# A change to a kernel

A Trainium2 kernel in raw Bass. Each change is traced through the code before it is run; then its result is given, and at the end why.

## The inputs

From the reference program:

~~~python
D_MODEL = 1024
BATCH = 1
SEQ = 128
DEPTH = 2
DEC_BATCH = 1
DEC_SEQ = 512
PAST_LEN = 128
GRID_W = 64
HEAD_DIM = 64
A_HEADS = 8
A_KV_HEADS = 2
WINDOW = 128
ATTN_BLOCK = 128
B_HEADS = 4
CONV_W = 5
GDN_CHUNK = 64
C_HEADS = 4
HGRN_CHUNK = 64
D_A = A_HEADS * HEAD_DIM
D_KV = A_KV_HEADS * HEAD_DIM
D_B = B_HEADS * HEAD_DIM
D_C = C_HEADS * HEAD_DIM
D_MIX = D_A + D_B + D_C
D_IN = (D_A + 2 * D_KV) + (4 * D_B + 4 * B_HEADS) + 5 * D_C
D_FF = 2816
N_EXPERTS = 8
TOP_K = 2
EXPERT_FF = 1024
ROPE_THETA = 10000.0
NORM_EPS = 1e-5
MASK_VALUE = -1e30
TINY = 1e-30
F32 = jnp.float32
kernel_name = 'hybrid_flow_backbone_step'
~~~

The reference program's inputs, by name, type and shape:

~~~text
x_prompt: float32 [1, 128, 1024]
x_sample: float32 [1, 512, 1024]
cache_k: float32 [1, 2, 128, 2, 64]
cache_v: float32 [1, 2, 128, 2, 64]
state_gdn: float32 [1, 2, 2, 4, 64, 64]
state_hgrn: float32 [1, 2, 2, 4, 64, 64]
c: float32 [1, 1024]
c_ctx: float32 [1024]
w_mod: float32 [2, 1024, 6144]
b_mod: float32 [2, 6144]
w_in: float32 [2, 1024, 3088]
conv_w: float32 [2, 5, 768]
attn_sink: float32 [2, 8]
gdn_a_log: float32 [2, 2, 4]
gdn_dt_bias: float32 [2, 2, 4]
gdn_norm_w: float32 [2, 64]
hgrn_lb: float32 [2, 2, 256]
hgrn_norm_w: float32 [2, 64]
w_out: float32 [2, 1024, 1024]
ln_g: float32 [2, 2, 1024]
ln_b: float32 [2, 2, 1024]
ffn_w1: float32 [1, 1024, 2816]
ffn_w3: float32 [1, 1024, 2816]
ffn_w2: float32 [1, 2816, 1024]
moe_router: float32 [1, 1024, 8]
moe_router_b: float32 [1, 8]
moe_w1: float32 [1, 8, 1024, 1024]
moe_w3: float32 [1, 8, 1024, 1024]
moe_w2: float32 [1, 8, 1024, 1024]
~~~

## The kernel

This version passes the check below. Parts that the changes do not touch are left out, as marked.

~~~python
from contextlib import ExitStack
import numpy as np
import concourse.bass as bass
from concourse import mybir
ALU = mybir.AluOpType
ACT = mybir.ActivationFunctionType
F32 = mybir.dt.float32
F16 = mybir.dt.float16
AX_X = mybir.AxisListType.X
P = 128
D = 1024
KT = D // P
LAT = 512
CTX = 128
NT = LAT + CTX
TT = NT // P
DEPTH = 2
HD = 64
D_IN = 3088
D_FF = 2816
NE = 8
EFF = 1024
CONV = 5
PADW = NT + 6
CVW = NT + 2
SLAB = 256
LEV = 7
SLOTS = 4
ALPHA = (2.0 * DEPTH) ** 0.25
ATT_SCALE = HD ** -0.5
WS = 1024.0
IWS = 1.0 / WS
OFF_BA, OFF_F, OFF_I, OFF_QC, OFF_GC, OFF_GB, OFF_B, OFF_KV = 1792, 1808, 2320, 2576, 2832, 1536, 768, 512
_WIDTH = [("ident", P), ("mean", 1), ("blk", P), ("rot", P), ("hg", 2 * 8 * P),
          ("mk", 2 * 8 * P), ("rev", 2 * P), ("am", 5 * P), ("tie", 64), ("cos", LAT), ("sin", LAT)]
CONST_AT = {}
# ... lines 37 to 40 left out
NCONST = _at
NRES = CONST_AT["cos"][0]
def constant_table():
    t = np.zeros((P, NCONST), np.float32)
    def put(name, a):
        o, w = CONST_AT[name]
        t[:, o:o + w] = np.asarray(a, np.float32).reshape(P, w)
# ... lines 48 to 65 left out
    hg = np.zeros((P, 8, P))
# ... lines 67 to 79 left out
    before = np.where(b >= a, 0.0, -1e30)
    after = np.where(b <= a, 0.0, -1e30)
# ... lines 82 to 84 left out
    return t
def chunk(d, n):
    return 4 if n == 4 else (n if d == 0 else 3 - n)
def cv_col(c):
    return c * P + (2 if c == 4 else 0)
def mod_pieces(x):
    return (2 * x, 2 * x + 1)
def mod_piece(i):
    return (0, i + 8) if i < 16 else (1, i - 16)
def mod_job(x):
    if x.startswith("*mp"):
        l, i = mod_piece(int(x[3:]))
        return f"{l}.mp{i}"
    l, i = mod_piece(4 * int(x[3:]))
    return f"{l}.mt{i // 4}"
def psum_plan():
    names = [f"xt{t}" for t in range(TT)] + ["par"]
    for i in range(8):
        names += [f"0.mp{i}"] + ([f"0.mt{i // 4}"] if i % 4 == 3 else [])
    loops = {}
    for l in range(DEPTH):
        j = [f"q{t}" for t in range(4)] + ["ka", "va"] + [f"b{t}" for t in range(6)]
        j += ["gb0", "gb1", "ba", "f0a", "f0b", "f1a", "f1b", "ia", "ib", "qc0", "qc1", "gc0", "gc1", "kout", "ckt"]
        j += [f"rot{t}" for t in range(5)]
        units = [f"{n}_{t}" for n in range(5) for t in range(4)]
        for x in range(len(units) + 1):
            if x < len(units):
                j.append("S" + units[x])
            if x >= 1:
                if l == 0:
                    j += ["*mp" + str(i) for i in mod_pieces(x - 1)]
                j += ["T" + units[x - 1], "O" + units[x - 1]]
                if l == 0 and x % 2 == 0:
                    j.append("*mt" + str(x // 2 - 1))
        j += [f"l2{t}" for t in range(4)] + [f"kv{t}" for t in range(TT)] + ["gate"]
        for n in range(5):
            j += [f"grow{n}", f"brow{n}", f"G{n}", f"KQ{n}"]
# ... lines 122 to 182 left out
def release(l, what):
    if what.startswith("wo"):
        return f"{l}.wo{2 * int(what[2]) + 1}"
    return f"{l}." + {"qa0": "q1", "qa1": "q3", "kv": "va", "b0": "b1", "b1": "b3", "b2": "b5",
                      "gb": "gb1", "ba": "ba", "f0": "f0b", "f1": "f1b", "i": "ib", "qc": "qc1", "gc": "gc1"}[what]
def backbone_kernel(nc, x_prompt, x_sample, cache_k, cache_v, state_gdn, state_hgrn, c, c_ctx, w_mod, b_mod, w_in,
# ... lines 189 to 191 left out
    PS, PS_BASE = psum_plan()
    WP, WP_BASE, WNAMES, SPLIT, SPLIT_BASE = weight_plan()
    SLABS = [D_FF // SLAB, NE * EFF // SLAB]
    A_BASE = [0, 2 * SLABS[0]]
    ES = EFF // SLAB
    ctx = ExitStack()
    with ctx:
        def sb(name, shape):
            return ctx.enter_context(nc.sbuf_tensor(name, shape, F32))
        def sem(name):
            return ctx.enter_context(nc.semaphore(name))
        const = sb("const", [P, NRES])
        xT = sb("xT", [P, KT, NT])
        hTf = sb("hT", [P, KT * NT])
        arena = sb("arena", [P, KT * NT + 5 * NT])
        extra = sb("extra", [P, 2560])
        wbuf = sb("wbuf", [P, 3, 2048])
        PADN, CVN = 6 * PADW, 6 * CVW
        mix = sb("mix", [P, PADN + CVN + 6 * NT + TT * 768])
        va = sb("va", [P, TT, P])
        cachek = sb("cachek", [P, P])
# ... lines 213 to 217 left out
        SG = sb("SG", [P, 4, P])
        SH = sb("SH", [P, 4, P])
# ... lines 220 to 223 left out
        dtb = sb("dtb", [P, DEPTH * 8])
        lbt = sb("lbt", [P, 512])
        siluc = sb("siluc", [P, 16])
        small = sb("small", [P, 2, 16])
        eps = sb("eps", [P, 2])
        wr = sb("wr", [P, KT, NE])
        brr = sb("brr", [P, NE])
        ebl = sb("ebl", [P, 4])
        modrow = sb("modrow", [P, 1024])
        wr16 = sb("wr16", [P, KT * NE])
        ps = ctx.enter_context(nc.psum_tensor("ps", [P, SLOTS, 1024], F32))
        def mem(t, at, *shape):
            v = t[:, at:at + int(np.prod(shape))]
            if len(shape) == 2:
                return v.rearrange("p (a b) -> p a b", a=shape[0])
            if len(shape) == 3:
                return v.rearrange("p (a b c) -> p a b c", a=shape[0], b=shape[1])
            return v
        def cst(name, *shape):
            o, w = CONST_AT[name]
            return mem(const, o, *(shape + (w // int(np.prod(shape)),)))
        def parts(v, *shape):
            h = v.bitcast(F16)
            n = int(np.prod(shape))
            return [h[:, i * n:(i + 1) * n].rearrange("p (a b) -> p a b", a=shape[0]) for i in range(2)]
        ident, blk, rot, am, tie = (cst(n) for n in ("ident", "blk", "rot", "am", "tie"))
        hT = mem(hTf, 0, KT, NT)
# ... lines 251 to 254 left out
        hg, mk, rev = cst("hg", 2, 8), cst("mk", 2, 8), cst("rev", 2)
# ... lines 256 to 266 left out
        lf = mem(mix, PADN + CVN + 6 * NT, TT, 512)
# ... lines 268 to 277 left out
        SPLIT_IN = [mem(arena, 2048 * i, 2048) for i in range(2)]
        SPLIT_OUT = [mem(mix, 2048 * i, 2048) for i in range(2)]
        FFN_AT = PADN + CVN + 6 * NT + TT * 768 - 3 * 2048
        SPLIT_FFN = [mem(mix, FFN_AT + 2048 * i, 2048) for i in range(3)]
        assert rt + 815 <= FFN_AT
        o2 = parts(mem(arena, 3200, KT * NT), KT, NT)
        cosT, sinT = mem(arena, 4096, LAT), mem(arena, 4096 + LAT, LAT)
        rtmp = mem(extra, 0, LAT)
        yacc = mem(arena, 0, KT, NT)
        xin = mem(arena, 0, TT, D)
        qk = mem(arena, KT * NT, 5, NT)
        a_s = [mem(arena, 1024 * i, 2, 512) for i in range(2)]
        a_pT = [mem(arena, 2048 + 1024 * i, 2, 512) for i in range(2)]
        lf2 = mem(arena, 0, TT * 512)
        sqb = mem(arena, 0, 4, CVW)
        rsb = [mem(arena, 4 * CVW + CVW * i, CVW) for i in range(2)]
        osq = mem(arena, 0, 4, NT)
        orb = [mem(arena, 4 * NT, NT), mem(extra, 0, NT)]
        EG, DM, LT, T_, Tt, Wb, AT = [mem(arena, 1024 * i, 8, P) for i in range(7)]
        vb = mem(arena, 7168, 8, HD)
        kbg = mem(arena, 7680, 8, HD)
        CS = [mem(extra, 1024 * i, 8, P) for i in range(2)]
        vnew = mem(extra, 2048, 8, HD)
        Eb = [mem(arena, 1024 * i, 8, P) for i in range(2)]
        QE = [mem(arena, 2048 + 896 * i, 7, P) for i in range(2)]
        KE = [mem(arena, 3840 + 896 * i, 7, P) for i in range(2)]
        PM = mem(arena, 5632, 8, P)
        AH = mem(arena, 6656, 8, P)
        QB = mem(arena, 7680, 4, P)
        KK = mem(extra, 0, 2, 256)
        KTt = mem(extra, 512, 4, P)
        KD = mem(extra, 1024, 2, 256)
        RV = mem(extra, 1536, 2, 256)
        lbrow = mem(extra, 0, 2, 512)
        rows = mem(extra, 1024, 3, P)
        LA, BETA, ZA, SP, BG, EGL, GC, EGC = (gates[:, i] for i in range(8))
        w_full = [sem(f"w_full{i}") for i in range(3)]
        ps_full = [sem(f"ps_full{i}") for i in range(SLOTS)]
        ps_free = [sem(f"ps_free{i}") for i in range(SLOTS)]
        sg = {n: sem(n) for n in (
            "act_chain dve_chain pool_chain "
            "tab_in x_in rope_in cache_in state_in out_done yt_out rows_clear s_clear w_hi w_lo wr_hi wr_ready "
            "w_scaled mod_ready x_ready hi_ready oa_hi oa_lo om_hi om_lo a_hi a_lo "
            "siluc_ready lb_in lb_exp h_ready pad_zero conv_done conv_silu rope_ready sm_in sm_exp prob_ready "
            "f_in f_ln lf_ready l2_sq l2_r l2_ready ab_in ab_exp la_ready g_ready "
            "eg_ready dm_in dm_exp vk_ready cs_ready t_ready "
            "kk_exp kk_ready kd_ready qe_ready ke_ready ah_ready o_zero o_sq r_ready o_ready "
            "z_ready sq_ready rstd_ready xn_ready v_in v_exp comb_ready g_comb").split()}
        OUTS = 16 * 6
        block = ctx.enter_context(nc.Block())
        class Lane:
            def __init__(self, eng, chain):
                self.eng, self.chain, self.made, self.took = eng, chain, {}, {}
            def do(self, ins, to=None):
                s = to or self.chain
                self.made[s] = self.made.get(s, 0) + 1
                ins.then_inc(sg[s], 1)
                self.eng.wait_ge(sg[s], self.made[s])
            def need(self, s, n=1):
                self.took[s] = self.took.get(s, 0) + n
                self.eng.wait_ge(sg[s], self.took[s])
            def full(self, job):
                slot, turn = PS[job]
                self.eng.wait_ge(ps_full[slot], turn + 1)
                return ps[:, slot]
            def free(self, ins, job):
                slot, turn = PS[job]
                ins.then_inc(ps_free[slot], 1)
                self.eng.wait_ge(ps_free[slot], turn + 1)
            def done(self, job):
                slot, turn = PS[job]
                self.eng.wait_ge(ps_free[slot], turn + 1)
        def wpiece(slot, n=256):
            return wbuf[:, slot, 0:8 * n].rearrange("p (k n) -> p k n", k=KT)
        IN_PIECES = ["qa0", "qa1", "kv", "b0", "b1", "b2", "gb", "ba", "f0", "f1", "i", "qc", "gc"]
        OUT_PIECES = ["wo0", "wo1", "wo2", "wo3"]
        def split_of(what):
            if what in IN_PIECES:
                i = IN_PIECES.index(what)
                return SPLIT_IN[i % 2], (16 if what == "ba" else 256), (IN_PIECES[i - 2] if i >= 2 else None)
            i = OUT_PIECES.index(what)
            return SPLIT_OUT[i % 2], 256, (OUT_PIECES[i - 2] if i >= 2 else None)
        def split_parts(what):
            region, n, _ = split_of(what)
            return parts(region[:, 0:KT * n], KT, n)
        def heads_of(state, f):
            return state.rearrange("d (r f) k v -> f k (d r) v", f=2)[f]
        def diag(S, f):
            return S[f * HD:(f + 1) * HD, :, f * HD:(f + 1) * HD]
        def per_half(v, f):
            return v[:, 4 * f:4 * f + 4].rearrange("p (d r) i -> p d r i", d=2)
        def per_dir(v, d):
            return v.rearrange("p (f e r) i -> p f e r i", f=2, e=2)[:, :, d]
        def gate_of(v, d, c):
            return v[:, d, 4 * c:4 * c + 4].rearrange("p (r f) -> p f r", r=2)
        def last_row(d):
            return P - 1 if d == 0 else 0
        xo = [(x_sample, t * P) for t in range(4)] + [(x_prompt, 0)]
        yo = [(y_sample, t * P) for t in range(4)] + [(y_prompt, 0)]
        groups = ((0, 0, LAT), (1, LAT, NT))
        def window(n):
            if n == 4:
                return None, 0, P, LAT, None
            if n == 0:
                return 2 * P, 0, 3 * P, 0, 2 * P
            return 0, P, (4 if n < 3 else 3) * P, (n - 1) * P, 0
        units = [(n, t) for n in range(5) for t in range(4)]
        @block.sync
        def _(sp):
# ... lines 387 to 391 left out
            def freed(slot):
                if last[slot] is None:
                    return
                l, what = last[slot]
                if what == "ffn":
                    sp.wait_ge(sg["w_lo"], SPLIT_BASE[l] + 3 * (SLABS[l] - 1) + slot + 1)
                elif what.startswith("mod"):
                    bank, turn = PS[f"{l}.mp{what[3:]}"]
                    sp.wait_ge(ps_full[bank], turn + 1)
                else:
                    sp.wait_ge(sg["w_lo"], SPLIT[f"{l}.{what}"] + 1)
            def fetch(name):
# ... lines 404 to 408 left out
                def cols(w, off, n):
                    return w[l].rearrange("(k p) n -> p k n", p=P)[:, :, off:off + n]
# ... lines 411 to 428 left out
                for o, i in parts:
                    sp.dma_start(o, i).then_inc(w_full[slot], 64 // len(parts))
            def slab(l, w1, w3, w2, i):
                for slot, src, dst in ((0, w1, wpiece(0)), (1, w3, wpiece(1)),
                                       (2, w2, wbuf[:, 2, :].rearrange("p (t n) -> p t n", t=2))):
                    sp.wait_ge(sg["w_lo"], i * 3 + (SPLIT_BASE[l] + slot - 2))
                    sp.dma_start(dst, src).then_inc(w_full[slot], 64)
# ... lines 436 to 463 left out
            L = Lane(sp, None)
# ... lines 465 to 471 left out
        def _(pool):
            L = Lane(pool, "pool_chain")
# ... lines 474 to 479 left out
            def lower(l, what):
                L.need("w_hi")
                _, n, _ = split_of(what)
                L.do(g.tensor_tensor(split_parts(what)[1], wpiece(WP[f"{l}.{what}"][0], n), split_parts(what)[0],
                                     ALU.subtract), "w_lo")
            for l in range(DEPTH):
# ... lines 486 to 488 left out
                if l:
                    pool.wait_ge(sg["out_done"], OUTS * l)
                pool.dma_start(mem(arena, 4096, 2 * LAT), table[:, NRES:NCONST]).then_inc(sg["rope_in"], 16)
                pool.dma_start(cachek[:, :], cache_k[0, l].rearrange("t g d -> t (g d)")).then_inc(sg["cache_in"], 16)
                pool.dma_start(cachev[:, :], cache_v[0, l].rearrange("t g d -> t (g d)")).then_inc(sg["cache_in"], 16)
                L.do(g.memset(mem(mix, 0, PADN), 0.0), "pad_zero")
# ... lines 495 to 530 left out
                                                 mk[:, :, v].unsqueeze(2).broadcast_to([P, 2, 2, P]), ALU.mult),
                                 "cs_ready" if f else None)
                L.done(f"{l}.gs4")
                for n in range(5):
                    L.done(f"{l}.hk{n}")
                    L.do(g.tensor_tensor(KD, KK, RV, ALU.mult), "kd_ready")
                    for x in range(4):
                        L.done(f"{l}.E{n}_{x}")
                        if x >= 2:
                            L.done(f"{l}.P{n}_{x - 2}_1")
                        L.do(g.tensor_tensor(KE[x % 2], Eb[x % 2][:, 0:7, :],
                                             KTt[:, x].unsqueeze(1).broadcast_to([P, 7, P]), ALU.mult), "ke_ready")
                    L.done(f"{l}.hs{n}")
                for S, dst in ((SG, new_sg), (SH, new_sh)):
                    for f in range(2):
                        pool.dma_start(heads_of(dst[0, l], f), diag(S, f)).then_inc(sg["out_done"], 16)
                L.do(g.tensor_tensor(osq, hT[:, 4:8, :], hT[:, 4:8, :], ALU.mult), "o_sq")
                L.need("oa_hi")
                L.do(g.tensor_tensor(o2[1][:, 0:4, :], hT[:, 0:4, :], o2[0][:, 0:4, :], ALU.subtract), "oa_lo")
                for what in OUT_PIECES:
                    lower(l, what)
                base, sbase = PS_BASE[l], SPLIT_BASE[l]
                def slab(i, e, i0):
                    for j in range(3):
                        pool.wait_ge(sg["w_hi"], i * 3 + (sbase + j + 1 + 3 * i0))
                        v = parts(SPLIT_FFN[j], KT, 256)
                        g.tensor_tensor(v[1], wpiece(j), v[0], ALU.subtract).then_inc(sg["w_lo"], 1)
                    if l % 2:
                        for t in range(2):
                            pool.wait_ge(ps_free[t], i * 3 + (base[t] + 1 + 3 * i0))
                            g.tensor_tensor(gbuf[:, t], gbuf[:, t], combB[:, e], ALU.mult).then_inc(sg["g_comb"], 1)
                    for t in range(2):
                        pool.wait_ge(sg["a_hi"], i * 2 + (A_BASE[l] + t + 1 + 2 * i0))
                        g.tensor_tensor(a2[1][:, t], gbuf[:, t], a2[0][:, t], ALU.subtract).then_inc(sg["a_lo"], 1)
                for e in range(NE if l % 2 else 1):
                    with pool.Fori(0, ES if l % 2 else SLABS[0]) as s:
# ... lines 567 to 570 left out
        def _(act):
            L = Lane(act, "act_chain")
            a = nc.scalar
            def copy(dst, src, job=None, scale=1.0):
                ins = a.activation(dst, src, ACT.Copy, scale=scale)
                L.free(ins, job) if job else L.do(ins)
            def upper(l, what):
                slot, turn = WP[f"{l}.{what}"]
                _, n, before = split_of(what)
                act.wait_ge(w_full[slot], 64 * (turn + 1))
                L.do(a.activation(wpiece(slot, n), wpiece(slot, n), ACT.Copy, scale=WS))
                if before:
                    L.full(release(l, before))
                L.do(a.activation(split_parts(what)[0], wpiece(slot, n), ACT.Copy), "w_hi")
            def upper_h(l, shift, scale, each):
                for k in range(KT):
                    if each:
                        L.need("x_ready")
                    for g_, a0, a1 in groups:
                        L.do(a.activation(h2[0][:, k, a0:a1], xT[:, k, a0:a1], ACT.Identity,
                                          scale=modT[:, l, scale + k, g_:g_ + 1], bias=modT[:, l, shift + k, g_:g_ + 1]),
                             "hi_ready" if g_ else None)
            def mod_row(l, i):
                j = f"{l}.mp{i}"
                copy(modrow[0:2, (i % 4) * 256:(i % 4 + 1) * 256], L.full(j)[0:2, 0:256], j)
# ... lines 596 to 625 left out
            for l in range(DEPTH):
                J = lambda name: f"{l}.{name}"
# ... lines 628 to 657 left out
                for t in range(2):
                    copy(qc[:, t, :], L.full(J(f"qc{t}"))[:, 0:NT], J(f"qc{t}"), IWS)
                for t in range(2):
                    L.free(a.activation(gbc[:, 2 + t, :], L.full(J(f"gc{t}"))[:, 0:NT], ACT.Silu, scale=IWS), J(f"gc{t}"))
                L.need("conv_done")
                L.do(a.activation(cv, cv, ACT.Silu), "conv_silu")
                copy(koutb[:, :], L.full(J("kout"))[:, 0:P], J("kout"))
                copy(cachekT[:, :], L.full(J("ckt"))[:, 0:P], J("ckt"))
                def exps(x):
                    n, t = units[x]
                    w = window(n)[2]
                    sm = small[:, x % 2]
                    L.need("sm_in")
                    for f in range(2):
                        L.do(a.activation(a_s[x % 2][:, f, 0:w], a_s[x % 2][:, f, 0:w], ACT.Exp, bias=sm[:, 2 + f:3 + f],
                                          accum_out=sm[:, 4 + f:5 + f]))
                    L.do(a.activation(sm[:, 6:8], sm[:, 6:8], ACT.Exp), "sm_exp")
                exps(0)
                for x, (n, t) in enumerate(units):
                    if x + 1 < len(units):
                        exps(x + 1)
                    if l == 0:
                        for i in mod_pieces(x):
                            mod_row(*mod_piece(i))
                    w = window(n)[2]
                    j = J(f"T{n}_{t}")
                    copy(a_pT[x % 2][:, :, 0:w], L.full(j).rearrange("p (f w) -> p f w", f=2)[:, :, 0:w], j)
                    j = J(f"O{n}_{t}")
                    copy(hT[:, t, n * P:(n + 1) * P], L.full(j)[:, 0:P], j)
                L.need("f_in")
                L.do(a.activation(lfd, lfd, ACT.Ln))
                L.do(a.activation(lf2, lf2, ACT.Ln), "f_ln")
                L.need("ab_in")
                L.do(a.activation(BETA, BETA, ACT.Exp, scale=-1.0))
                L.do(a.activation(SP, SP, ACT.Exp, scale=-1.0))
                L.do(a.activation(SP, SP, ACT.Ln, bias=1.0), "ab_exp")
                for t in range(4):
                    if t >= 2:
# ... lines 696 to 707 left out
                for n in range(5):
                    if n:
                        L.done(J(f"gs{n - 1}"))
                    s = L.full(J(f"grow{n}"))
                    L.do(a.activation(EG, s.rearrange("p (m i) -> p m i", m=8), ACT.Exp), "eg_ready")
                    L.need("dm_in")
                    L.do(a.activation(DM, DM, ACT.Exp), "dm_exp")
                    for v in range(1, LEV):
                        j = J(f"W{n}_{v}")
                        copy(Wb, L.full(j).rearrange("p (m i) -> p m i", m=8), j)
                    s = L.full(J(f"uw{n}"))
                    copy(u_b, s[:, 0:512].rearrange("p (m i) -> p m i", m=8))
                    copy(wT_b, s[:, 512:1024].rearrange("p (m i) -> p m i", m=4), J(f"uw{n}"))
                L.done(J("gs4"))
                for n in range(5):
                    if n:
                        L.done(J(f"hs{n - 1}"))
                    for d in range(2):
                        L.do(a.activation(KK[:, d], lf[:, chunk(d, n), d * 256:(d + 1) * 256], ACT.Exp),
                             "kk_exp" if d else None)
                    s = L.full(J(f"hk{n}"))
                    copy(KTt, s[:, 0:512].rearrange("p (m i) -> p m i", m=4))
                    L.free(a.activation(RV, s[:, 512:1024].rearrange("p (m i) -> p m i", m=2), ACT.Exp), J(f"hk{n}"))
                    for x in range(4):
                        if x >= 2:
                            L.done(J(f"P{n}_{x - 2}_1"))
                        j = J(f"E{n}_{x}")
                        L.free(a.activation(Eb[x % 2], L.full(j).rearrange("p (m i) -> p m i", m=8), ACT.Exp), j)
                L.done(J("hs4"))
                L.do(a.activation(o2[0][:, 0:4, :], hT[:, 0:4, :], ACT.Copy), "oa_hi")
                for t in range(4):
                    if t >= 2:
                        L.need("o_ready")
                    j = J(f"rs{t}")
                    L.free(a.activation(orb[t % 2], L.full(j)[:, 0:NT], ACT.Ln, scale=1.0 / HD, bias=eps[:, 0:1]), j)
                    L.do(a.activation(orb[t % 2], orb[t % 2], ACT.Exp, scale=-0.5), "r_ready")
                for t in range(4):
                    if t >= 2:
# ... lines 746 to 749 left out
                def norm(i):
                    L.done(J(f"mean{i}"))
                    L.do(a.activation(hT[:, :, :], xT[:, :, :], ACT.Square), "sq_ready")
                    j = J(f"var{i}")
                    L.free(a.activation(rstd, L.full(j)[:, 0:NT], ACT.Ln, bias=eps[:, 0:1]), j)
                    L.do(a.activation(rstd, rstd, ACT.Exp, scale=-0.5), "rstd_ready")
# ... lines 756 to 765 left out
                def slab(i):
                    for j, (bank, k) in enumerate(((1, -2), (3, -2), (3, 0))):
                        act.wait_ge(w_full[j], i * 64 + 64 * (WP_BASE[l][j] + 1))
                        a.activation(wpiece(j), wpiece(j), ACT.Copy, scale=WS).then_inc(sg["w_scaled"], 1)
                        act.wait_ge(sg["w_scaled"], i * 3 + (3 * A_BASE[l] // 2 + j + 1))
                        act.wait_ge(ps_full[bank], i * 3 + (base[bank] + k))
                        a.activation(parts(SPLIT_FFN[j], KT, 256)[0], wpiece(j), ACT.Copy).then_inc(sg["w_hi"], 1)
                    for t in range(2):
                        act.wait_ge(ps_full[t], i * 3 + (base[t] + 1))
                        a.activation(gbuf[:, t], ps[:, t, 0:NT], ACT.Silu, scale=IWS).then_inc(ps_free[t], 1)
                    for t in range(2):
                        act.wait_ge(ps_free[2 + t], i * 3 + (base[2 + t] + 1))
                        a.activation(a2[0][:, t], gbuf[:, t], ACT.Copy).then_inc(sg["a_hi"], 1)
                    act.wait_ge(sg["a_lo"], i * 2 + (A_BASE[l] + 2))
                if l % 2 == 0:
# ... lines 781 to 814 left out
        def _(dve):
            L = Lane(dve, "dve_chain")
            v_ = nc.vector
            def tt(o, x, y, op, to=None, job=None):
                ins = v_.tensor_tensor(o, x, y, op)
                L.free(ins, job) if job else L.do(ins, to)
            def ts(o, x, s1, op0, s2=None, op1=ALU.bypass, to=None, job=None):
                ins = v_.tensor_scalar(o, x, s1, s2, op0, op1)
                L.free(ins, job) if job else L.do(ins, to)
            def stt(o, x, s, y, op0, op1, to=None, job=None):
                ins = v_.scalar_tensor_tensor(out=o, in0=x, scalar=s, in1=y, op0=op0, op1=op1)
                L.free(ins, job) if job else L.do(ins, to)
# ... lines 827 to 838 left out
            def modulate(l, shift, scale):
                for k in range(KT):
                    for g, a0, a1 in groups:
                        ts(htmp[:, a0:a1], xT[:, k, a0:a1], modT[:, l, scale + k, g:g + 1], ALU.mult,
                           modT[:, l, shift + k, g:g + 1], ALU.add)
                    L.need("hi_ready")
                    tt(h2[1][:, k, :], htmp, h2[0][:, k, :], ALU.subtract, to="h_ready")
                ts(xT[:, :, :], xT[:, :, :], ALPHA, ALU.mult)
            def norm(l, i):
                j = f"{l}.mean{i}"
                tt(xT[:, :, :], xT[:, :, :], L.full(j)[:, 0:NT].unsqueeze(1).broadcast_to([P, KT, NT]), ALU.subtract, job=j)
                L.need("rstd_ready")
                tt(xT[:, :, :], xT[:, :, :], rstd.unsqueeze(1).broadcast_to([P, KT, NT]), ALU.mult)
                for k in range(KT):
                    at = P + (l * 2 + i - 1) * KT + k
                    ts(xT[:, k, :], xT[:, k, :], par[:, at:at + 1], ALU.mult, par[:, 32 + at:33 + at], ALU.add,
                       to="xn_ready" if (l, i) == (DEPTH - 1, 2) else "x_ready")
            def mod_chunk(l, c):
                j = f"{l}.mt{c}"
                M = modT[:, l, 8 * c:8 * c + 8, :]
                s = L.full(j)[:, 0:16].rearrange("p (t g) -> p t g", g=2)
                b = par[:, 48 * l + 8 * c:48 * l + 8 * c + 8].unsqueeze(2).broadcast_to([P, 8, 2])
                tt(M, s, b, ALU.add, job=j)
                if c % 3 == 1:
                    ts(M, M, 1.0, ALU.add, to="mod_ready" if (l, c) == (0, 1) else None)
                if c % 3 == 2:
                    ts(M, M, IWS, ALU.mult)
            mod_chunk(0, 0)
            mod_chunk(0, 1)
            for l in range(DEPTH):
                J = lambda name: f"{l}.{name}"
# ... lines 870 to 890 left out
                def scores(x):
                    n, t = units[x]
                    _, _, w, _, m0 = window(n)
                    sm, S = small[:, x % 2], a_s[x % 2][:, :, 0:w]
                    j = J(f"S{n}_{t}")
                    s = L.full(j).rearrange("p (f w) -> p f w", f=2)[:, :, 0:w]
                    if n == 4:
                        ts(S, s, ATT_SCALE, ALU.mult, job=j)
                    else:
                        stt(S, s, ATT_SCALE, am[:, m0:m0 + w].unsqueeze(1).broadcast_to([P, 2, w]), ALU.mult, ALU.add, job=j)
                    L.do(v_.tensor_reduce(sm[:, 0:2], S, AX_X, ALU.max))
                    snk = sink[:, l * 8 + t:l * 8 + t + 5:4]
                    tt(sm[:, 0:2], sm[:, 0:2], snk, ALU.max)
                    ts(sm[:, 2:4], sm[:, 0:2], -1.0, ALU.mult)
                    tt(sm[:, 6:8], snk, sm[:, 0:2], ALU.subtract, to="sm_in")
                def divide(x):
                    w = window(units[x][0])[2]
                    sm, S = small[:, x % 2], a_s[x % 2]
                    L.need("sm_exp")
                    tt(sm[:, 8:10], sm[:, 4:6], sm[:, 6:8], ALU.add)
                    L.do(v_.reciprocal(sm[:, 10:12], sm[:, 8:10]))
                    for f in range(2):
                        ts(S[:, f, 0:w], S[:, f, 0:w], sm[:, 10 + f:11 + f], ALU.mult, to="prob_ready" if f else None)
                scores(0)
                for x in range(len(units)):
                    if x + 1 < len(units):
                        scores(x + 1)
                    divide(x)
                    if l == 0 and x % 2:
                        lm, i = mod_piece(2 * (x - 1))
                        mod_chunk(lm, i // 4)
                L.done(J("O4_3"))
# ... lines 923 to 935 left out
                def by_head(v):
                    return v[:, l * 8:l * 8 + 8].rearrange("p (d h) -> p d h", d=2).unsqueeze(2).broadcast_to([P, 2, TT, 4])
                def four(v):
                    return v.rearrange("p d (t h) -> p d t h", t=TT)
# ... lines 940 to 1001 left out
                    def weigh_q(x):
                        d, r = divmod(x, 2)
                        cc = chunk(d, n) * P
                        L.done(J(f"E{n}_{x}"))
                        q = qc[:, r, cc:cc + P]
                        tt(QE[x % 2], Eb[x % 2][:, 0:7, :], q.unsqueeze(1).broadcast_to([P, 7, P]), ALU.mult)
                        tt(QB[:, x], Eb[x % 2][:, 7, :], q, ALU.mult)
                        L.do(v_.tensor_copy(ebl[:, x:x + 1], Eb[x % 2][:, 7, last_row(d):last_row(d) + 1]), "qe_ready")
# ... lines 1010 to 1066 left out
        def _(pe):
            L = Lane(pe, None)
            mm_, tr_ = nc.tensor.matmul, nc.tensor.transpose
            def open_(job):
                slot, turn = PS[job]
                if turn:
                    pe.wait_ge(ps_free[slot], turn)
                return ps[:, slot]
            def close(ins, job):
                ins.then_inc(ps_full[PS[job][0]], 1)
            def piece(name):
                slot, turn = WP[name]
                pe.wait_ge(w_full[slot], 64 * (turn + 1))
                return wpiece(slot)
            def mm(o, w, x, first=True, last=True):
                return mm_(o, w, x, start=first, stop=last, skip_group_check=True)
            def wide(s, w, x, first, last):
                mm(s[:, 0:LAT], w, x[:, 0:LAT], first, last)
                return mm(s[:, LAT:NT], w, x[:, LAT:NT], first, last)
            def split_piece(l, what):
                pe.wait_ge(sg["w_lo"], SPLIT[f"{l}.{what}"] + 1)
                return split_parts(what)
            def three(s, w, x, first, last):
                wide(s, w[0], x[0], first, False)
                wide(s, w[0], x[1], False, False)
                return wide(s, w[1], x[0], False, last)
            def project(l, what, job, lo, x, arriving=False):
                w = split_piece(l, what)
                s = open_(job)
                for k in range(KT):
                    if arriving:
                        L.need("h_ready")
                    ins = three(s, [v[:, k, lo:lo + P] for v in w], [v[:, k] for v in x], k == 0, k == KT - 1)
                close(ins, job)
            cvec = siluc[:, :].rearrange("p (g k) -> p k g", g=2)
            def mod_piece_job(l, i):
                w = piece(f"{l}.mod{i}")
                s = open_(f"{l}.mp{i}")
                for k in range(KT):
                    ins = mm(s[0:2, 0:256], cvec[:, k], w[:, k], k == 0, k == KT - 1)
                close(ins, f"{l}.mp{i}")
            def mod_turn(l, c):
                s = open_(f"{l}.mt{c}")
                L.done(f"{l}.mp{4 * c + 3}")
                for k in range(KT):
                    ins = tr_(s[:, 2 * k:2 * k + 2], modrow[0:2, k * P:(k + 1) * P], ident[0:2, 0:2])
                close(ins, f"{l}.mt{c}")
# ... lines 1114 to 1129 left out
            for l in range(DEPTH):
                J = lambda name: f"{l}.{name}"
# ... lines 1132 to 1135 left out
                def tokens(job, w, cols, tiles):
                    s = open_(job)
                    lo, hi = cols
                    n = hi - lo
                    for i, t in enumerate(tiles):
                        for k in range(KT):
                            for a_, b_ in ((0, 0), (0, 1), (1, 0)):
                                ins = mm(s[:, i * n:(i + 1) * n], h2[a_][:, k, t * P:(t + 1) * P], w[b_][:, k, lo:hi],
                                         k + a_ + b_ == 0, (k, a_) == (KT - 1, 1))
                    close(ins, job)
# ... lines 1146 to 1169 left out
                L.done(J("va"))
                def score(x):
                    n, t = units[x]
                    cache_at, band_at, w, tok, _ = window(n)
                    s = open_(J(f"S{n}_{t}"))
                    for f in range(2):
                        r0, r1 = f * HD, (f + 1) * HD
                        q = qk[r0:r1, t, n * P:(n + 1) * P]
                        band = w - (P if cache_at is not None else 0)
                        ins = mm(s[:, f * 512 + band_at:f * 512 + band_at + band], q, qk[r0:r1, 4, tok:tok + band])
                        if cache_at is not None:
                            ins = mm(s[:, f * 512 + cache_at:f * 512 + cache_at + P], q, cachekT[r0:r1, :])
                    close(ins, J(f"S{n}_{t}"))
                score(0)
                for x, (n, t) in enumerate(units):
                    if x + 1 < len(units):
                        score(x + 1)
                    if l == 0:
                        for i in mod_pieces(x):
                            mod_piece_job(*mod_piece(i))
                    cache_at, band_at, w, tok, _ = window(n)
                    L.need("prob_ready")
                    s = open_(J(f"T{n}_{t}"))
                    for f in range(2):
                        for b in range(w // P):
                            ins = tr_(s[:, f * 512 + b * P:f * 512 + (b + 1) * P], a_s[x % 2][:, f, b * P:(b + 1) * P], ident)
                    close(ins, J(f"T{n}_{t}"))
                    s = open_(J(f"O{n}_{t}"))
                    L.done(J(f"T{n}_{t}"))
                    for f in range(2):
                        for b in range(w // P):
                            if cache_at is not None and b * P == cache_at:
                                vals = cachev[:, f * HD:(f + 1) * HD]
                            else:
                                vals = va[:, (tok + b * P - band_at) // P, f * HD:(f + 1) * HD]
                            ins = mm(s[f * HD:(f + 1) * HD, 0:P], vals, a_pT[x % 2][:, f, b * P:(b + 1) * P],
                                     b == 0, b == w // P - 1)
                    close(ins, J(f"O{n}_{t}"))
                    if l == 0 and x % 2:
                        lm, i = mod_piece(2 * (x - 1))
                        mod_turn(lm, i // 4)
                L.need("l2_sq")
                for t in range(4):
                    s = open_(J(f"l2{t}"))
                    mm(s[:, 0:512], blk, sqb[:, t, 0:512])
# ... lines 1215 to 1235 left out
                    def gate_row(v, d, r, f):
                        at = 4 * chunk(d, n) + 2 * r + f
                        return v[:, d, at:at + 1].broadcast_to([P, P])
                    def at(m):
                        return slice(m * P, (m + 1) * P)
# ... lines 1241 to 1308 left out
                    close(ins, J(f"gs{n}"))
                for n in range(5):
                    L.need("kk_ready")
                    s = open_(J(f"hk{n}"))
                    for x in range(4):
                        tr_(s[:, x * P:(x + 1) * P], KK[:, x // 2, (x % 2) * P:(x % 2 + 1) * P], ident)
                    for d in range(2):
                        ins = mm(s[:, 512 + d * 256:512 + (d + 1) * 256], rev[:, d], lf[:, chunk(d, n), d * 256:(d + 1) * 256])
                    close(ins, J(f"hk{n}"))
                    def exponents(x):
                        d, r = divmod(x, 2)
                        s = open_(J(f"E{n}_{x}"))
                        for b in range(2):
                            ins = mm(s[:, b * 512:(b + 1) * 512], lf[:, chunk(d, n), x * P:(x + 1) * P], hg[:, d, 4 * b:4 * b + 4])
                        close(ins, J(f"E{n}_{x}"))
                    exponents(0)
                    for x in range(4):
                        if x < 3:
                            exponents(x + 1)
                        d, r = divmod(x, 2)
                        L.need("qe_ready")
                        L.need("ke_ready")
                        for f in range(2):
                            r0, r1 = f * HD, (f + 1) * HD
# ... lines 1333 to 1365 left out
                def over_features(job, x):
                    s = open_(job)
                    for k in range(KT):
                        ins = wide(s, mean, x[:, k], k == 0, k == KT - 1)
                    close(ins, job)
# ... lines 1371 to 1403 left out
                    def down(m, t):
                        return three(ps[:, m % 4], [v[:, t, m * P:(m + 1) * P] for v in w2], [v[:, t] for v in a2],
                                     t == 0, t == 1)
# ... lines 1407 to 1434 left out
PAR_DMAS = 16
_INS = ["x_prompt", "x_sample", "cache_k", "cache_v", "state_gdn", "state_hgrn", "c", "c_ctx", "w_mod", "b_mod", "w_in",
        "conv_w", "attn_sink", "gdn_a_log", "gdn_dt_bias", "gdn_norm_w", "hgrn_lb", "hgrn_norm_w", "w_out", "ln_g", "ln_b",
        "ffn_w1", "ffn_w3", "ffn_w2", "moe_router", "moe_router_b", "moe_w1", "moe_w3", "moe_w2"]
_OUTS = [(1, CTX, D), (1, LAT, D), (1, DEPTH, CTX, 2, HD), (1, DEPTH, CTX, 2, HD), (1, DEPTH, 2, 4, HD, HD),
         (1, DEPTH, 2, 4, HD, HD)]
def kernel(**inputs):
# ... lines 1442 to 1445 left out
    for name in _INS + ["table"]:
        a = np.ascontiguousarray(constant_table() if name == "table" else inputs[name])
        arrays[f"in_{name}"] = a
        args.append(nc.dram_tensor(f"in_{name}", a.shape, mybir.dt.from_np(a.dtype), kind="ExternalInput").ap())
    for i, shape in enumerate(_OUTS):
        args.append(nc.dram_tensor(f"out_{i}", shape, F32, kind="ExternalOutput").ap())
# ... lines 1452 to 1455 left out
~~~

## The check

Each version is built for the chip and then run in the instruction-level simulator with its race detector on. The run must end, and the outputs must be finite and agree with the reference within bounds. A version can fail by a data race, a semaphore race, a deadlock, NaN or inf, wrong values, a read of memory that it has not written, or a refusal by the build. The simulator fills memory that was never written with NaN and refuses most reads of bytes that still belong to an earlier tile.

## Change 1, to the kernel above

~~~diff
--- before.py
+++ after.py
@@ -107,15 +107,18 @@
         j += ["gb0", "gb1", "ba", "f0a", "f0b", "f1a", "f1b", "ia", "ib", "qc0", "qc1", "gc0", "gc1", "kout", "ckt"]
         j += [f"rot{t}" for t in range(5)]
         units = [f"{n}_{t}" for n in range(5) for t in range(4)]
-        for x in range(len(units) + 1):
-            if x < len(units):
-                j.append("S" + units[x])
-            if x >= 1:
-                if l == 0:
-                    j += ["*mp" + str(i) for i in mod_pieces(x - 1)]
-                j += ["T" + units[x - 1], "O" + units[x - 1]]
-                if l == 0 and x % 2 == 0:
-                    j.append("*mt" + str(x // 2 - 1))
+        j += ["S" + units[0], "S" + units[1]]
+        for x in range(len(units)):
+            if x + 2 < len(units):
+                j.append("S" + units[x + 2])
+            j.append("T" + units[x])
+            if l == 0:
+                j += ["*mp" + str(i) for i in mod_pieces(x)]
+            if x:
+                j.append("O" + units[x - 1])
+            if l == 0 and x % 2:
+                j.append("*mt" + str(x // 2))
+        j.append("O" + units[-1])
         j += [f"l2{t}" for t in range(4)] + [f"kv{t}" for t in range(TT)] + ["gate"]
         for n in range(5):
             j += [f"grow{n}", f"brow{n}", f"G{n}", f"KQ{n}"]
@@ -224,12 +227,13 @@
         dtb = sb("dtb", [P, DEPTH * 8])
         lbt = sb("lbt", [P, 512])
         siluc = sb("siluc", [P, 16])
-        small = sb("small", [P, 2, 16])
+        small = sb("small", [P, 3, 16])
         eps = sb("eps", [P, 2])
         wr = sb("wr", [P, KT, NE])
         brr = sb("brr", [P, NE])
         ebl = sb("ebl", [P, 4])
         modrow = sb("modrow", [P, 1024])
+        revb = sb("revb", [P, P])
         wr16 = sb("wr16", [P, KT * NE])
         ps = ctx.enter_context(nc.psum_tensor("ps", [P, SLOTS, 1024], F32))
         def mem(t, at, *shape):
@@ -286,7 +290,7 @@
         yacc = mem(arena, 0, KT, NT)
         xin = mem(arena, 0, TT, D)
         qk = mem(arena, KT * NT, 5, NT)
-        a_s = [mem(arena, 1024 * i, 2, 512) for i in range(2)]
+        a_s = [mem(arena, 1024 * i, 2, 512) for i in (0, 1, 4)]
         a_pT = [mem(arena, 2048 + 1024 * i, 2, 512) for i in range(2)]
         lf2 = mem(arena, 0, TT * 512)
         sqb = mem(arena, 0, 4, CVW)
@@ -308,6 +312,9 @@
         KTt = mem(extra, 512, 4, P)
         KD = mem(extra, 1024, 2, 256)
         RV = mem(extra, 1536, 2, 256)
+        lp = parts(mem(extra, 2048, 512), 2, 256)
+        hg16 = modrow[:, :].bitcast(F16).rearrange("p (d v i) -> p d v i", d=2, v=8)
+        rev16 = revb[:, :].bitcast(F16).rearrange("p (d i) -> p d i", d=2)
         lbrow = mem(extra, 0, 2, 512)
         rows = mem(extra, 1024, 3, P)
         LA, BETA, ZA, SP, BG, EGL, GC, EGC = (gates[:, i] for i in range(8))
@@ -321,7 +328,7 @@
             "siluc_ready lb_in lb_exp h_ready pad_zero conv_done conv_silu rope_ready sm_in sm_exp prob_ready "
             "f_in f_ln lf_ready l2_sq l2_r l2_ready ab_in ab_exp la_ready g_ready "
             "eg_ready dm_in dm_exp vk_ready cs_ready t_ready "
-            "kk_exp kk_ready kd_ready qe_ready ke_ready ah_ready o_zero o_sq r_ready o_ready "
+            "hg_ready lp_hi lp_lo kk_exp kk_ready kd_ready qe_ready ke_ready ah_ready o_zero o_sq r_ready o_ready "
             "z_ready sq_ready rstd_ready xn_ready v_in v_exp comb_ready g_comb").split()}
         OUTS = 16 * 6
         block = ctx.enter_context(nc.Block())
@@ -531,6 +538,12 @@
                                                  mk[:, :, v].unsqueeze(2).broadcast_to([P, 2, 2, P]), ALU.mult),
                                  "cs_ready" if f else None)
                 L.done(f"{l}.gs4")
+                def lower_gates(n):
+                    L.need("lp_hi")
+                    for d in range(2):
+                        L.do(g.tensor_tensor(lp[1][:, d], lf[:, chunk(d, n), d * 256:(d + 1) * 256], lp[0][:, d],
+                                             ALU.subtract), "lp_lo" if d else None)
+                lower_gates(0)
                 for n in range(5):
                     L.done(f"{l}.hk{n}")
                     L.do(g.tensor_tensor(KD, KK, RV, ALU.mult), "kd_ready")
@@ -540,6 +553,8 @@
                             L.done(f"{l}.P{n}_{x - 2}_1")
                         L.do(g.tensor_tensor(KE[x % 2], Eb[x % 2][:, 0:7, :],
                                              KTt[:, x].unsqueeze(1).broadcast_to([P, 7, P]), ALU.mult), "ke_ready")
+                    if n < 4:
+                        lower_gates(n + 1)
                     L.done(f"{l}.hs{n}")
                 for S, dst in ((SG, new_sg), (SH, new_sh)):
                     for f in range(2):
@@ -666,24 +681,34 @@
                 def exps(x):
                     n, t = units[x]
                     w = window(n)[2]
-                    sm = small[:, x % 2]
+                    sm = small[:, x % 3]
                     L.need("sm_in")
                     for f in range(2):
-                        L.do(a.activation(a_s[x % 2][:, f, 0:w], a_s[x % 2][:, f, 0:w], ACT.Exp, bias=sm[:, 2 + f:3 + f],
+                        L.do(a.activation(a_s[x % 3][:, f, 0:w], a_s[x % 3][:, f, 0:w], ACT.Exp, bias=sm[:, 2 + f:3 + f],
                                           accum_out=sm[:, 4 + f:5 + f]))
                     L.do(a.activation(sm[:, 6:8], sm[:, 6:8], ACT.Exp), "sm_exp")
+                def output(x):
+                    n, t = units[x]
+                    j = J(f"O{n}_{t}")
+                    copy(hT[:, t, n * P:(n + 1) * P], L.full(j)[:, 0:P], j)
                 exps(0)
+                exps(1)
                 for x, (n, t) in enumerate(units):
-                    if x + 1 < len(units):
-                        exps(x + 1)
+                    w = window(n)[2]
+                    j = J(f"T{n}_{t}")
+                    copy(a_pT[x % 2][:, :, 0:w], L.full(j).rearrange("p (f w) -> p f w", f=2)[:, :, 0:w], j)
                     if l == 0:
                         for i in mod_pieces(x):
                             mod_row(*mod_piece(i))
-                    w = window(n)[2]
-                    j = J(f"T{n}_{t}")
-                    copy(a_pT[x % 2][:, :, 0:w], L.full(j).rearrange("p (f w) -> p f w", f=2)[:, :, 0:w], j)
-                    j = J(f"O{n}_{t}")
-                    copy(hT[:, t, n * P:(n + 1) * P], L.full(j)[:, 0:P], j)
+                    if x:
+                        output(x - 1)
+                    if x + 2 < len(units):
+                        exps(x + 2)
+                output(len(units) - 1)
+                if l == 0:
+                    L.full(f"1.mt{5}")
+                    L.do(a.activation(hg16, hg, ACT.Copy))
+                    L.do(a.activation(rev16, rev, ACT.Copy), "hg_ready")
                 L.need("f_in")
                 L.do(a.activation(lfd, lfd, ACT.Ln))
                 L.do(a.activation(lf2, lf2, ACT.Ln), "f_ln")
@@ -719,6 +744,11 @@
                     copy(u_b, s[:, 0:512].rearrange("p (m i) -> p m i", m=8))
                     copy(wT_b, s[:, 512:1024].rearrange("p (m i) -> p m i", m=4), J(f"uw{n}"))
                 L.done(J("gs4"))
+                def upper_gates(n):
+                    for d in range(2):
+                        L.do(a.activation(lp[0][:, d], lf[:, chunk(d, n), d * 256:(d + 1) * 256], ACT.Copy),
+                             "lp_hi" if d else None)
+                upper_gates(0)
                 for n in range(5):
                     if n:
                         L.done(J(f"hs{n - 1}"))
@@ -733,6 +763,8 @@
                             L.done(J(f"P{n}_{x - 2}_1"))
                         j = J(f"E{n}_{x}")
                         L.free(a.activation(Eb[x % 2], L.full(j).rearrange("p (m i) -> p m i", m=8), ACT.Exp), j)
+                    if n < 4:
+                        upper_gates(n + 1)
                 L.done(J("hs4"))
                 L.do(a.activation(o2[0][:, 0:4, :], hT[:, 0:4, :], ACT.Copy), "oa_hi")
                 for t in range(4):
@@ -891,7 +923,7 @@
                 def scores(x):
                     n, t = units[x]
                     _, _, w, _, m0 = window(n)
-                    sm, S = small[:, x % 2], a_s[x % 2][:, :, 0:w]
+                    sm, S = small[:, x % 3], a_s[x % 3][:, :, 0:w]
                     j = J(f"S{n}_{t}")
                     s = L.full(j).rearrange("p (f w) -> p f w", f=2)[:, :, 0:w]
                     if n == 4:
@@ -905,17 +937,20 @@
                     tt(sm[:, 6:8], snk, sm[:, 0:2], ALU.subtract, to="sm_in")
                 def divide(x):
                     w = window(units[x][0])[2]
-                    sm, S = small[:, x % 2], a_s[x % 2]
+                    sm, S = small[:, x % 3], a_s[x % 3]
                     L.need("sm_exp")
                     tt(sm[:, 8:10], sm[:, 4:6], sm[:, 6:8], ALU.add)
                     L.do(v_.reciprocal(sm[:, 10:12], sm[:, 8:10]))
                     for f in range(2):
                         ts(S[:, f, 0:w], S[:, f, 0:w], sm[:, 10 + f:11 + f], ALU.mult, to="prob_ready" if f else None)
                 scores(0)
+                scores(1)
+                divide(0)
                 for x in range(len(units)):
+                    if x + 2 < len(units):
+                        scores(x + 2)
                     if x + 1 < len(units):
-                        scores(x + 1)
-                    divide(x)
+                        divide(x + 1)
                     if l == 0 and x % 2:
                         lm, i = mod_piece(2 * (x - 1))
                         mod_chunk(lm, i // 4)
@@ -1180,20 +1215,9 @@
                         if cache_at is not None:
                             ins = mm(s[:, f * 512 + cache_at:f * 512 + cache_at + P], q, cachekT[r0:r1, :])
                     close(ins, J(f"S{n}_{t}"))
-                score(0)
-                for x, (n, t) in enumerate(units):
-                    if x + 1 < len(units):
-                        score(x + 1)
-                    if l == 0:
-                        for i in mod_pieces(x):
-                            mod_piece_job(*mod_piece(i))
+                def output(x):
+                    n, t = units[x]
                     cache_at, band_at, w, tok, _ = window(n)
-                    L.need("prob_ready")
-                    s = open_(J(f"T{n}_{t}"))
-                    for f in range(2):
-                        for b in range(w // P):
-                            ins = tr_(s[:, f * 512 + b * P:f * 512 + (b + 1) * P], a_s[x % 2][:, f, b * P:(b + 1) * P], ident)
-                    close(ins, J(f"T{n}_{t}"))
                     s = open_(J(f"O{n}_{t}"))
                     L.done(J(f"T{n}_{t}"))
                     for f in range(2):
@@ -1205,9 +1229,27 @@
                             ins = mm(s[f * HD:(f + 1) * HD, 0:P], vals, a_pT[x % 2][:, f, b * P:(b + 1) * P],
                                      b == 0, b == w // P - 1)
                     close(ins, J(f"O{n}_{t}"))
+                score(0)
+                score(1)
+                for x, (n, t) in enumerate(units):
+                    if x + 2 < len(units):
+                        score(x + 2)
+                    w = window(n)[2]
+                    L.need("prob_ready")
+                    s = open_(J(f"T{n}_{t}"))
+                    for f in range(2):
+                        for b in range(w // P):
+                            ins = tr_(s[:, f * 512 + b * P:f * 512 + (b + 1) * P], a_s[x % 3][:, f, b * P:(b + 1) * P], ident)
+                    close(ins, J(f"T{n}_{t}"))
+                    if l == 0:
+                        for i in mod_pieces(x):
+                            mod_piece_job(*mod_piece(i))
+                    if x:
+                        output(x - 1)
                     if l == 0 and x % 2:
                         lm, i = mod_piece(2 * (x - 1))
                         mod_turn(lm, i // 4)
+                output(len(units) - 1)
                 L.need("l2_sq")
                 for t in range(4):
                     s = open_(J(f"l2{t}"))
@@ -1309,17 +1351,23 @@
                     close(ins, J(f"gs{n}"))
                 for n in range(5):
                     L.need("kk_ready")
+                    L.need("lp_lo")
+                    if (l, n) == (0, 0):
+                        L.need("hg_ready")
                     s = open_(J(f"hk{n}"))
                     for x in range(4):
                         tr_(s[:, x * P:(x + 1) * P], KK[:, x // 2, (x % 2) * P:(x % 2 + 1) * P], ident)
                     for d in range(2):
-                        ins = mm(s[:, 512 + d * 256:512 + (d + 1) * 256], rev[:, d], lf[:, chunk(d, n), d * 256:(d + 1) * 256])
+                        for i in range(2):
+                            ins = mm(s[:, 512 + d * 256:512 + (d + 1) * 256], rev16[:, d], lp[i][:, d], i == 0, i == 1)
                     close(ins, J(f"hk{n}"))
                     def exponents(x):
                         d, r = divmod(x, 2)
                         s = open_(J(f"E{n}_{x}"))
                         for b in range(2):
-                            ins = mm(s[:, b * 512:(b + 1) * 512], lf[:, chunk(d, n), x * P:(x + 1) * P], hg[:, d, 4 * b:4 * b + 4])
+                            for i in range(2):
+                                ins = mm(s[:, b * 512:(b + 1) * 512], lp[i][:, d, r * P:(r + 1) * P],
+                                         hg16[:, d, 4 * b:4 * b + 4], i == 0, i == 1)
                         close(ins, J(f"E{n}_{x}"))
                     exponents(0)
                     for x in range(4):
~~~

### Trace

1. The diff, hunk by hunk.
 - `psum_plan`: attention jobs become S0, S1, then per x: S(x+2), T(x), two mp in layer 0, O(x-1), mt on odd x; the last is O19.
 - Allocation: `small` goes to 3 rows; new `revb` [P,128] F32.
 - `a_s` gains a third buffer at arena 4096.
 - Views: `lp` at extra 2048, `hg16` over `modrow`, `rev16` over `revb`.
 - Semaphores: `hg_ready`, `lp_hi`, `lp_lo`.
 - Pool: `lower_gates(n)`.
 - ACT: attention reordered, `hg16`/`rev16` written, `upper_gates(n)` added.
 - DVE: two scores ahead, one divide ahead.
 - PE: score two ahead, O one behind, and fp16 two-term matmuls in `hk` and `E`.

2. Plan against PE issue. Plan: S0 S1 | S2 T0 mp0 mp1 | S3 T1 mp2 mp3 O0 mt0 | S4 T2 mp4 mp5 O1. PE: `score(0)`, `score(1)`, then score(x+2), T, two `mod_piece_job`, `output(x-1)`, `mod_turn` on odd x. These agree. At x=19 both give T19, mp38, mp39, O18, mt9, O19. For x=1, `mod_piece(0)` is (0,8), so `mod_turn(0,2)`; `*mt0` maps to `0.mt2`. For x=19, `mod_piece(36)` is (1,20), giving `1.mt5`. Job totals stay 20/20/20/40/10. Slot assignment is in omitted lines.

3. Can slots close a cycle? Assume a rotation over four slots, so each job needs the one four back freed. In layer 0, even x: S needs an mp, T an mp, mp0 the last O, mp1 the last mt, O(x-1) needs S(x+2). Odd x: S needs T(x-1), mt needs T(x). The tightest is O(x-1) on S(x+2). DVE frees S(x+2) in `scores(x+2)`, which follows `divide(x)`; that needs `exps(x)`, run by ACT at the end of trip x-2 (before the loop for 0 and 1). In layer 1, S needs an old O, T(x) needs S(x+1), and O(x-1) needs T(x-1). `scores(x+1)` precedes `divide(x)`. No cycle under the rotation; another assignment cannot be checked.

4. Engine order by hand.
 - DVE: scores0, scores1, divide0, scores2, divide1, scores3, divide2, mod_chunk.
 - ACT: exps0, exps1, T0 copy, mod rows, exps2, T1 copy, mod rows, O0 copy, exps3.
 - PE's T2 needs the third `prob_ready`, hence the third `sm_exp`, given before T1 copy.
 - The first mod_chunk needs mt0, which needs O0 issued, which needs scores3; DVE does that earlier.
 - Last trips: ACT runs exps19 at x=17, DVE divide19 at x=18, PE T19 at x=19, ACT T19 copy, O18, O19. PE issues O18, O19 likewise.

5. Is `a_s[0]` overwritten by scores3 while T0 reads it? DVE waits for S3 full. PE issues T0 in trip 0 and S3 in trip 1; the Trainium skill's TensorE page states that MATMULs complete in program order, and a PE transpose is a MATMUL. S3's increment therefore covers T0. For x=10, scores13 writes row 1 after S13, issued in trip 11 after T10. `small[x % 3]` was last read by divide(x-3) on DVE, which its own chain wait completes. Closed.

6. Is `a_pT[x % 2]` overwritten under O(x-2)? ACT takes `L.full` of O(x-2) in trip x-1, before T(x)'s copy. PE's O waits for `L.done` of T. At x=2, O0 was seen full in trip 1.

7. The third `a_s` spans arena 4096 to 5120. `a_pT` ends at 4096 and `qk` begins at 5120, so neither overlaps. `cosT`/`sinT` occupy exactly these columns. Scores read rotated `qk`, and the first write is scores2, after S0, S1 and S2. Rope code lies in omitted lines; if DVE reads the tables, its chain completes those reads first. A reader on another engine still busy cannot be excluded. Layer 1's table DMA waits for `out_done` at 96, whose state stores are issued after the whole recurrence. `lf2`, `sqb` and the GDN buffers follow `L.done(J("O4_3"))` on DVE or later handshakes.

8. `modrow` during the shifted pipeline: mod rows of trip 2 overwrite columns transposed by mt0. ACT first waits for mp4 full, issued after mt0 on PE. The `hg16` write waits for `1.mt5` full, the final transpose. 1024 F32 gives 2048 F16, equal to 2*8*128; `revb` gives 256, equal to 2*128. ACT writes both before `hg_ready`, and PE takes that once at (0,0). In layer 1 no printed line rewrites either.

9. `lp`: extra has 2560 columns and 2048+512 ends exactly there. 512 F32 is 1024 F16, two parts of 2*256. It lies over `vnew`. ACT writes only after `L.done(J("gs4"))`, after the state matmuls. `KD` and `RV` end at 2048, so they stay apart.

10. Does `upper_gates(n+1)` overwrite `lp[0]` under a reader? ACT has taken `L.full` of E{n}_3, after every `hk` and `E` matmul of n. Pool's read of `lp[0]` finished before `lp_lo`, which PE needed before those matmuls. Pool writes `lp[1]` only after the new `lp_hi`. Per n there is one `lp_hi` (d=1), one `lp_lo` and one need on each side: 5 per layer, 10 in all. Pool reaches `lower_gates(n+1)` before `L.done(hs{n})`, and ACT's `upper_gates(n+1)` follows its E{n}_3 copy without waiting for hs{n}, so PE at n+1 is fed.

11. Operand legality and PSUM. The stationary is [P,128] F16; moving is [P,4,128] or [P,256], both F16. Output is fp32, at most 512 columns, in one bank. In `hk`, d=0 finishes both terms before d=1's start clears the bank's bits, so no open sum is lost. Both operands of every new matmul are F16. Pool reads F32 and F16 from SBUF and writes F16, as `lower` does.

12. Values. `lp[i][:, d, r*P:...]` equals old `lf[:, chunk, x*P:...]` since x=2d+r. High plus low halves leave about 22 bits, against exponentials of gate sums. `hg` and `rev` have no low part; their entries are built in omitted lines, and masks of 0 and ±1 are exact. Non-representable entries would hurt, but nothing printed suggests them.

13. Space grows by 64+512 = 576 bytes per partition. Printed tensors sum to about 207,164 bytes against about 208 KiB, with several tensors unseen, so the total cannot be formed. A residual risk of refusal stays.

14. Weighing. No fault follows from printed lines. The riskiest new access is `upper_gates(n+1)` over `lp[0]`, closed by `L.full(j)` on E{n}_3; next is `a_s[2]` over the rope tables, resting partly on unseen lines. Space and table exactness remain smaller doubts. The forecast is that the version passes.

Verdict before the run: it passes the check (chance of passing: 84 in 100).

### Result

The version passed the check.

## Why change 1 passed

A near version produced NaN or inf:

~~~text
NonfiniteError: cachek has 232 nan elements, 1.416015625%
~~~

From that version to this one:

~~~diff
--- before.py
+++ after.py
@@ -234,4 +234,5 @@
         ebl = sb("ebl", [P, 4])
         modrow = sb("modrow", [P, 1024])
+        revb = sb("revb", [P, P])
         wr16 = sb("wr16", [P, KT * NE])
         ps = ctx.enter_context(nc.psum_tensor("ps", [P, SLOTS, 1024], F32))
@@ -314,5 +315,5 @@
         lp = parts(mem(extra, 2048, 512), 2, 256)
         hg16 = modrow[:, :].bitcast(F16).rearrange("p (d v i) -> p d v i", d=2, v=8)
-        rev16 = cachek[:, :].bitcast(F16).rearrange("p (d i) -> p d i", d=2)
+        rev16 = revb[:, :].bitcast(F16).rearrange("p (d i) -> p d i", d=2)
         lbrow = mem(extra, 0, 2, 512)
         rows = mem(extra, 1024, 3, P)
~~~

The easiest place to break is a constant cast once and read in both layers. ACT writes `rev16` only under `if l == 0:`, and PE takes `hg_ready` only at `(l, n) == (0, 0)`, yet `rev16[:, d]` is the stationary operand in layer 1 too. Its bytes must therefore outlive layer 0. The line that keeps this right is `revb = sb("revb", [P, P])`: no printed line but the `rev16` cast writes that tensor.

The near version put `rev16` over `cachek`. At the start of each layer Pool runs `pool.dma_start(cachek[:, :], cache_k[0, l]...)`, so layer 1 replaces the fp16 table with fp32 cache data. No later line casts the table again.

The message names `cachek`, not the instruction. 232 is 1.416015625% of 16384, the element count of one `rev16[:, d]`. About one in 32 of the 8192 low halves, 256, would carry an all-ones fp16 exponent if their bits were random. The likely reader is thus the layer 1 `hk` matmul.

`hg16` over `modrow` survives because mod rows run in layer 0 only and `L.full(f"1.mt{5}")` precedes the cast. The deciding rule, that a table written once needs bytes nobody rewrites, comes from the code.

The trace in hindsight. The forecast was right. Step 8 decided it: `hg_ready` is taken once and "In layer 1 no printed line rewrites either". It asked the right question of `modrow` and `revb`, though step 14 ranked other accesses as riskier. The sum in step 13 recounts to 51,791 F32 columns, 207,164 bytes, with several tensors unseen; the pass settles that the build found room. Steps 2, 3 and 7 left doubts to omitted lines (slot assignment, readers of the rope tables); the pass shows no fault there in the simulator. Step 12 guessed at entries of 0 and ±1, since `constant_table` is partly left out; the pass shows only that the outputs stay within bounds. Behaviour on a chip is not run.

To carry over. When a change casts a constant once in the first layer and reads it in every layer, list every writer of the bytes beneath its view, per-layer DMA reloads included, up to the last read.
